# A change to a kernel

A Trainium2 kernel in raw Bass. Each change is traced through the code before it is run; then its result is given, and at the end why.

## The inputs

From the reference program:

~~~python
D_MODEL = 1024
BATCH = 1
SEQ = 512
DEPTH = 2
N_MIXERS = 2
N_NSA_LAYERS = (DEPTH + N_MIXERS - 1) // N_MIXERS
N_DIFF_LAYERS = DEPTH // N_MIXERS
REL_BUCKETS = 32
REL_MAX_DIST = 128
N_BIAS_MAPS = 16
NSA_HEADS = 16
NSA_GROUPS = 4
NSA_HPG = NSA_HEADS // NSA_GROUPS
NSA_HEAD_DIM = D_MODEL // NSA_HEADS
NSA_WIDTH = NSA_HEADS * NSA_HEAD_DIM
NSA_KV = NSA_GROUPS * NSA_HEAD_DIM
CMP_BLOCK = 32
CMP_STRIDE = 16
CMP_HIDDEN = 2 * NSA_HEAD_DIM
SEL_BLOCK = 64
SEL_TOPK = 8
WINDOW = 512
NSA_QBLOCK = 64
NSA_SPLIT_SIZES = [NSA_WIDTH] + [NSA_KV] * 6 + [3 * NSA_HEADS, NSA_WIDTH]
NSA_IN = sum(NSA_SPLIT_SIZES)
DIFF_HEADS = 8
DIFF_HALF = D_MODEL // (2 * DIFF_HEADS)
DIFF_VDIM = 2 * DIFF_HALF
DIFF_WIDTH = DIFF_HEADS * DIFF_VDIM
DIFF_IN = 4 * DIFF_WIDTH
DIFF_QBLOCK = 128
NEG = -1e30
BIG = 1e9
EPS = 1e-6
GRID_W = 64
NA_WIN_ROWS = 8
NA_WIN_COLS = 16
NA_HEADS = 16
NA_HEAD_DIM = D_MODEL // NA_HEADS
MLA_HEADS = 16
MLA_Q_RANK = 384
MLA_KV_RANK = 256
MLA_NOPE = 64
def setup_inputs(seed=0):
    out = dict(first_inputs(seed))
    for name, value in second_inputs(seed + 1).items():
        if name != "x":
            out[name + "_2"] = value
    return out
def setup_inputs(seed=0):
    import zlib
    import numpy as np
    out = dict(_drawn_inputs(seed))
    spreads = {}
    factors = {'diff_lambda_k1': 3.055,
     'diff_lambda_k2': 2.743,
     'norm_g_2': 6.584,
     'na_rpb_2': 8.0,
     'mla_q_norm_2': 8.0,
     'mla_kv_norm_2': 8.0,
     'ple_norm_2': 115.894}
    for name, (base, spread) in spreads.items():
        noise = np.random.default_rng([zlib.crc32(name.encode()), seed]).standard_normal(out[name].shape)
        drawn = base * np.exp(spread * noise) if base else spread * noise
        out[name] = __import__('jax').numpy.asarray(drawn.astype(out[name].dtype))
    for name, factor in factors.items():
        out[name] = (out[name] * factor).astype(out[name].dtype)
    return out
~~~

## The kernel

This version passes the check below. Parts that the changes do not touch are left out, as marked.

~~~python
from contextlib import ExitStack
import numpy as np
import concourse.bass as bass
from concourse import mybir
F32 = mybir.dt.float32
F32R = mybir.dt.float32r
ALU = mybir.AluOpType
ACT = mybir.ActivationFunctionType
AX = mybir.AxisListType.X
P = 128
D = 1024
T = 512
NT = T // P
KC = D // P
# ... lines 15 to 19 left out
HEADS = 16
# ... lines 21 to 31 left out
RUNS = {}
N_UNITS = 0
N_BLOCKS = 0
def _run(name, blocks, nks, width, mode, k0=0, parts=None):
# ... lines 36 to 38 left out
    RUNS[name] = dict(name=name, blocks=blocks, nks=nks, width=width, mode=mode, k0=k0, parts=parts,
                      unit=N_UNITS, block=N_BLOCKS, taker=taker,
# ... lines 41 to 70 left out
_run("mla_q", 3, (3,), 512, "features")
_run("mla_out", 2, (4, 4), 512, "tokens")
# ... lines 73 to 75 left out
def _program(nc, A, out):
    with ExitStack() as ctx:
        def sb(name, cols, dt=F32):
            return ctx.enter_context(nc.sbuf_tensor(name, [P, cols], dt))
        def sem(name):
            return ctx.enter_context(nc.semaphore(name))
        x = sb("x", NT * D)
        U_AT = (nc.sbuf_base + 31) // 32 * 32
        sb("u_place", KC * T)
        u_hi = nc.alloc_sbuf_tensor_at("u_hi", [P, KC * T], F32R, offset=U_AT)
        u_free = nc.alloc_sbuf_tensor_at("u_free", [P, KC * T], F32, offset=U_AT)
        U_LO_AT = (nc.sbuf_base + 31) // 32 * 32
        sb("u_low_place", KC * T)
        u_lo = nc.alloc_sbuf_tensor_at("u_lo", [P, KC * T], F32R, offset=U_LO_AT)
        u_low_free = nc.alloc_sbuf_tensor_at("u_low_free", [P, KC * T], F32, offset=U_LO_AT)
        gain = [sb(f"gain{b}", D) for b in range(2)]
# ... lines 92 to 102 left out
        SLOT, BEFORE, NTH = list(range(SLOTS)), [None] * SLOTS, [0] * SLOTS
        swapped = [RUNS[name]["unit"] + 1 for name in ("diff_out", "na_out")]
        for n in range(SLOTS, N_UNITS):
            late = n - RUNS["mla_out"]["unit"]
# ... lines 107 to 111 left out
        def ring(name, slot, part, cols, dt):
            return nc.alloc_sbuf_tensor_at(f"{name}{slot}", [P, cols], dt, offset=RING_AT + 4 * (2 * slot + part) * UNIT)
# ... lines 114 to 152 left out
        LAG = 3
        MLA_SCALE = (64 + ROPE) ** -0.5
        QH, QL, KH, KL, VH, VL = (n * KC * T for n in range(6))
        class Flow:
            def __init__(self, name, steps, branches, last=None, shift=1):
                self.name, self.list, self.steps, self.branches = name, steps, len(steps), branches
                self.groups, self.last, self.shift = self.steps // (2 * branches), last, shift
# ... lines 160 to 163 left out
                self.turned, self.high, self.low = sem(f"{name}_turned"), sem(f"{name}_high"), sem(f"{name}_low")
# ... lines 165 to 187 left out
        mla_flow = Flow("mla", full_steps(HEADS // 2), 1, "mla_q")
        def keys(f, i):
            return P * len(f.list[i][3])
        def p_map(f, i, m, n):
            s = i % 4
            home = w_free[SLOT[RUNS[f.name + "_out"]["unit"] + 2]]
            if f is na_flow:
                return home[:, s * T + m * 2 * P:s * T + m * 2 * P + n]
            return home[:, s * 2 * T + m * T:s * 2 * T + m * T + n]
        def stat_of(buf, i, m, count=1):
            c = (i % 4) * 2 + m
            return buf[:, c:c + count]
        def pt_step(f, i):
            return i + 2 if f is mla_flow else i
# ... lines 202 to 212 left out
        def strip_of(u, m, n):
            home = (gain[0], spare)[u % 2]
            return home[:, m * T + T - n:m * T + T]
# ... lines 216 to 227 left out
        mla_chain, final_chain = Chain(4, 0, pre=6), Chain(6, 0, pre=9)
        Y = 2 * KC * T
        def pairs_before(run):
            return sum(r["blocks"] for r in RUNS.values() if r["unit"] < run["unit"] and len(r["nks"]) == 2)
        def consumed(n):
            run = max((r for r in RUNS.values() if r["unit"] <= n), key=lambda r: r["unit"])
            i, a = divmod(n - run["unit"], len(run["nks"]))
# ... lines 235 to 240 stand in the diff
                sp.dma_start(w_raw[SLOT[n]][:], A["weights"][n]).then_inc(w_loaded[SLOT[n]], 16)
            for t in range(NT):
                sp.dma_start(x[:, t * D:(t + 1) * D], A["x"][t * P:(t + 1) * P]).then_inc(x_in[t], 16)
                if t == 0:
                    unit(0)
            unit(1)
# ... lines 247 to 256 stand in the diff
            for t in range(NT):
                sp.wait_ge(chain_normed, final_chain.n + t + 1)
                tile = bass.AP(out.tensor, 16 * t * D, [[D, 16], [GRID_W * D, 8], [1, D]])
                sp.dma_start(tile, at(final_chain.xn + t * D, D)).then_inc(out_written, 16)
            sp.wait_ge(out_written, 16 * NT)
        def piece(part, parts):
            return slice(part * UNIT // parts, (part + 1) * UNIT // parts)
        def split_high(act, n, part=0, parts=1):
            b = SLOT[n]
            act.wait_ge(w_loaded[b], 16 * (NTH[n] + 1))
            c = piece(part, parts)
            high = nc.scalar.activation(w_hi[b][:, c], w_raw[b][:, c], ACT.Copy)
            if part + 1 == parts:
                high.then_inc(w_high, 1)
        def split_low(pool, n, part=None, parts=4):
            b = SLOT[n]
            pool.wait_ge(w_high, n + 1)
            c = slice(0, UNIT) if part is None else piece(part, parts)
            low = nc.gpsimd.tensor_tensor(w_lo[b][:, c], w_raw[b][:, c], w_hi[b][:, c].bitcast(F32), ALU.subtract)
            if part in (None, parts - 1):
                low.then_inc(w_ready, 1)
        def next_unit(run, i, a):
            return run["unit"] + len(run["nks"]) * (i if run["parts"] == run["blocks"] else 0) + a + 2
# ... lines 280 to 286 left out
        def products(pe, run, i, a, j, banks=4, gated_by=None, between=None, base=0, chunks=None):
# ... lines 288 to 290 left out
            b = SLOT[run["unit"] + a + (0 if wide else u * i)]
# ... lines 292 to 315 left out
        def project_tensor(pe, name, banks=4, gated_by=None, only=None, between=None, begun=False, base=0):
            run = RUNS[name]
            u = len(run["nks"])
            for i in only or range(run["parts"]):
                for a in range(1 if begun else 0, u):
                    pe.wait_ge(w_ready, run["unit"] + (0 if run["parts"] > run["blocks"] else u * i) + a + 1)
# ... lines 322 to 330 left out
        def gated_half(pe, f):
            run = RUNS[f.name + "_out"]
            pe.wait_ge(w_ready, run["unit"] + 2)
            for j, chunks, last in ((0, (0, 1, 2), False), (1, (0, 1, 2), False), (0, (3,), True), (1, (3,), True),
                                    (2, None, True), (3, None, True)):
                mm = products(pe, run, 0, 1, j, gated_by=f, chunks=chunks)
                if last:
                    mm.then_inc(bank_done, 1)
        def begin_last(pe, f):
            run = RUNS[f.last]
            pe.wait_ge(w_ready, run["unit"] + 3)
# ... lines 342 to 344 left out
        def last_keys(pe, f, j):
            run = RUNS[f.last]
            pe.wait_ge(w_ready, run["unit"] + run["blocks"] * len(run["nks"]))
            products(pe, run, run["blocks"] - 1, len(run["nks"]) - 1, j, base=4).then_inc(bank_done, 1)
        def last_taken(f, j):
            return 4 + RUNS[f.last]["taken"] + 4 * (RUNS[f.last]["blocks"] - 1) + j + 1
        def last_place(f):
            return (QH, QL, MLA_SCALE) if f is mla_flow else (KH, KL, 1.0)
        def last_keys_high(act, f, j):
            high, _, scale = last_place(f)
            act.wait_ge(bank_done, 4 * (RUNS[f.last]["block"] + RUNS[f.last]["blocks"] - 1) + j + 1)
            at_ = high + (4 + j) * T
            nc.scalar.activation(split[:, at_:at_ + T], bank(4 + j), ACT.Copy, scale=scale).then_inc(split_hi, 1)
        def last_keys_low(dve, f, nth, j):
            high, low, scale = last_place(f)
            dve.wait_ge(split_hi, 4 * (nth + 1) + j + 1)
            hi_, lo_ = high + (4 + j) * T, low + (4 + j) * T
# ... lines 362 to 364 left out
        def project_pool(pool, name, ends=False):
            run = RUNS[name]
            for i in range(run["blocks"]):
                for a in range(len(run["nks"])):
                    if not (ends and i == run["blocks"] - 1 and a == len(run["nks"]) - 1):
                        split_low(pool, next_unit(run, i, a))
# ... lines 371 to 409 left out
        def split_features_act(high, scale=1.0):
            def take(i, j):
                at_ = high + j * T + i * 4 * T
                return nc.scalar.activation(split[:, at_:at_ + T], bank(j), ACT.Copy, scale=scale)
            return take
        def split_features_dve(name, nth, high, low, scale=1.0):
            def take(i, j):
                nc.vector.wait_ge(split_hi, 4 * (nth + i) + j + 1)
                hi_, lo_ = high + j * T + i * 4 * T, low + j * T + i * 4 * T
# ... lines 419 to 483 left out
        def load_gain(act, k):
            act.dma_start(gain[k % 2][:], bass.AP(A["gains"].tensor, k * D, [[0, P], [1, D]])).then_inc(gain_in[k % 2], 16)
# ... lines 486 to 508 left out
        def project_turning(pe, c, name, order):
            run = RUNS[name]
            for a, j, turning in order:
                pe.wait_ge(w_ready, run["unit"] + a + 1)
# ... lines 513 to 520 left out
        def project_by_tile(pe, name, gated_by, between):
            run = RUNS[name]
            for j in range(NT):
                for a in range(2):
                    pe.wait_ge(w_ready, run["unit"] + 2 + a + 1)
# ... lines 526 to 535 left out
        def square_x(act, c, t):
            if c is first_chain:
                act.wait_ge(x_in[t], 16)
            elif c in ple_chains:
                act.wait_ge(bank_free["dve"], 4 + RUNS[("na_out", "mla_out")[ple_chains.index(c)]]["taken"] + 4 + t + 1)
# ... lines 541 to 546 left out
        def high_tile(act, c, t):
            for h in range(2):
                act.wait_ge(chain_turned, c.two + 2 * t + h + 1)
                nc.scalar.activation(turned_chunks(u_hi, t, h), bank(turn_bank(t, h)).rearrange("p (c t) -> p c t", c=4),
                                     ACT.Copy).then_inc(chain_high, 1)
        def split_next(act, name, i, a):
            split_high(act, next_unit(RUNS[name], i, a))
        def split_next_low(pool, name, i, a):
            split_low(pool, next_unit(RUNS[name], i, a))
# ... lines 556 to 590 left out
        def chain_pool(pool, c, name):
# ... lines 592 to 595 left out
            nc.gpsimd.tensor_scalar(stat_col(Y_SUM, 0, NT), stat_col(Y_EARLY, 0, NT), EPS, None, ALU.add).then_inc(chain_y_sum, 1)
# ... lines 597 to 617 left out
        def add_y(dve, c, name, t):
# ... lines 619 to 621 left out
            nc.vector.scalar_tensor_tensor(out=x_tile(t, 0, D), in0=at(Y + t * D, D), scalar=stat_col(Y_RSTD, t),
                                           in1=x_tile(t, 0, D), op0=ALU.mult, op1=ALU.add).then_inc(chain_summed, 1)
        def norm_tile(dve, c, t):
            dve.wait_ge(chain_x_rstd, c.n + t + 1)
            nc.vector.scalar_tensor_tensor(out=at(c.xn + t * D, D), in0=x_tile(t, 0, D), scalar=stat_col(X_RSTD, t),
                                           in1=gain[c.pre % 2][:], op0=ALU.mult, op1=ALU.mult).then_inc(chain_normed, 1)
# ... lines 628 to 654 left out
        def begin(eng, f):
            run = RUNS[f.name + "_out"]
            eng.wait_ge(bank_free["dve"], 4 + run["taken"] - (4 if f.last else 0))
# ... lines 658 to 668 left out
        def first_output(pe, f, j):
            run = RUNS[f.name + "_out"]
            pe.wait_ge(w_ready, run["unit"] + 1)
# ... lines 672 to 675 left out
        def load_strips(act, f, u):
            if u >= 2:
                act.wait_ge(f.taken, 2 * 4 * f.branches * (u - 1))
            for m in range(2):
                if f is na_flow:
                    home, bias = near_bias(u, m), A["near"][2 * u + m]
                else:
                    home = (gain[0], spare)[u % 2][:, m * T:(m + 1) * T]
                    bias = A["strips"][2 * u + m if f is diff_flow else (2 * (u // 4) + m) * 4 + u % 4]
                act.dma_start(home, bias).then_inc(f.strip[u % 2], 16)
# ... lines 686 to 698 left out
        def diff_tensor(pe, f):
# ... lines 700 to 711 left out
            def turn(i):
# ... lines 713 to 716 left out
                if i >= 2:
                    pe.wait_ge(f.low, i - 1)
# ... lines 719 to 721 left out
            def values(d):
                u = f.list[2 * d][0]
                pe.wait_ge(f.low, 2 * d + 2)
# ... lines 725 to 759 left out
        def diff_vector(dve, f):
            def score(i):
# ... lines 762 to 767 left out
                for m in range(2):
                    dve.wait_ge(f.scored, 2 * i + m + 1)
                    nc.vector.tensor_tensor_reduce(
                        out=p_map(f, i, m, n), in0=score_bank(i, m, n), in1=strip_of(u, m, n), scale=-1.0, scalar=BIG,
                        op0=ALU.add, op1=ALU.min, accum_out=stat_of(neg_max, i, m)).then_inc(f.taken, 1)
# ... lines 773 to 778 left out
            def combine(i):
                n = keys(f, i)
                dve.wait_ge(diff_scaled, i + 1)
                nc.vector.scalar_tensor_tensor(out=p_map(f, i, 0, n), in0=p_map(f, i, 1, n), scalar=stat_of(inv, i, 0),
                                               in1=p_map(f, i, 0, n), op0=ALU.mult, op1=ALU.add).then_inc(f.p, 1)
            def low(i):
                n = keys(f, i)
                dve.wait_ge(f.high, i + 1)
                if i >= 4:
                    dve.wait_ge(f.pv, i // 2 - 1)
                c = pt_cols(i, 0, n)
                nc.vector.tensor_tensor(u_lo[:, c], bank(4 + i % 2, n), u_hi[:, c].bitcast(F32), ALU.subtract).then_inc(f.low, 1)
# ... lines 791 to 816 left out
        def diff_scalar(act, f):
            def high(i):
                n = keys(f, i)
                act.wait_ge(f.turned, i + 1)
                if i >= 4:
                    act.wait_ge(f.pv, i // 2 - 1)
                nc.scalar.activation(u_hi[:, pt_cols(i, 0, n)], bank(4 + i % 2, n), ACT.Copy).then_inc(f.high, 1)
# ... lines 824 to 833 left out
            for i in range(f.steps + LAG + 5):
# ... lines 835 to 845 left out
                if 0 <= i - LAG < f.steps:
                    high(i - LAG)
                if 8 <= i < 12:
                    split_high(act, RUNS["diff_out"]["unit"] + 1, i - 8, 4)
        LOW_STEPS = (12, 15, 16, 19, 20, 23, 24, 27)
        def diff_pool(pool, f):
# ... lines 852 to 855 left out
            def root_heads(d):
                pool.wait_ge(head_sum, 2 * d + 2)
                for r in range(2):
                    pool.wait_ge(head_square, 2 * d + r + 1)
                    nc.gpsimd.tensor_scalar(head_stat(1, d, r), head_stat(0, d, r), 1.0 / P, head_eps(2 * d + r), ALU.mult, ALU.add)\
# ... lines 861 to 864 left out
            def split_heads(d):
                u, h, _, _ = f.list[2 * d]
                o = head_out_place(d).rearrange("p (r c) -> p r c", r=4)
                high_, low_ = (split[:, part + u * T:part + (u + 1) * T].rearrange("p (c r) -> p r c", r=8)[:, 4 * h:4 * h + 4, :]
                               for part in (QH, QL))
# ... lines 870 to 873 left out
            for i in range(f.steps + LAG + 5):
                if i < f.steps:
                    square_sum(i)
                if i in LOW_STEPS:
                    split_low(pool, RUNS["diff_out"]["unit"] + 1, LOW_STEPS.index(i), 8)
# ... lines 879 to 884 left out
        QP_SLOT = SLOT[RUNS["mla_out"]["unit"] + 1]
        q_rope, k_rope = (w_hi[QP_SLOT], w_lo[QP_SLOT]), (spare_r[:, 0:T], spare_r[:, T:2 * T])
        N_PCT, N_VZ, N_CK, N_PC, N_REP, N_OUT = 16384, 18432, 20480, 20608, 20608, 22656
        def out_place(f):
            if f is na_flow:
                return spare[:, 0:2 * T]
            return at(N_OUT, 2 * T) if f is nsa_flow else gain[1][:, 0:2 * T]
# ... lines 892 to 894 left out
        def score_products(f, i, m):
# ... lines 896 to 902 left out
            first, last = f.list[i][3][0], f.list[i][3][-1]
            def moving(b):
                if f is na_flow and last > first + 1:
                    c = split[rows, b + first * P:b + first * P + 1]
                    return bass.AP(c.tensor, c.offset, [c.ap[0], [(last - first) * P, 2], [1, P]])
                return split[rows, b + first * P:b + first * P + n]
            return [(split[rows, a + q:a + q + P], moving(b)) for a, b in ((QL, kh), (QH, kl), (QH, kh))]
        def rotary_products(f, i, m):
            u, qt = f.list[i][0], f.list[i][2]
            r, c = 64 * m + 32 * (u % 2), (u // 2) * T + qt * P
            return [(q_rope[a][r:r + 32, c:c + P], k_rope[b][r:r + 32, :]) for a, b in ((1, 0), (0, 1), (0, 0))]
# ... lines 914 to 924 left out
        def bias_of(f, i, m):
            n = keys(f, i)
            if f is mla_flow:
# ... lines 928 to 932 left out
        def near_bias(u, m):
            if u % 2 == 0:
                return gain[m][:]
            return w_raw[SLOT[RUNS["na_out"]["unit"] + 2]][:, m * D:(m + 1) * D]
# ... lines 937 to 942 left out
        def pair_tensor(pe, f):
            B = f.branches
            def scores(i):
# ... lines 946 to 950 left out
                for nth in range(3):
                    for m in range(2):
                        mm = nc.tensor.matmul(score_place(f, i, m), *products[m][nth], start=(nth == 0),
                                              stop=(nth == 2 and f is not mla_flow))
                        if nth == 2 and f is not mla_flow:
                            mm.then_inc(f.scored, 1)
            def rotary_scores(steps):
                for i in steps:
                    if i % 8 == 0:
                        pe.wait_ge(rope_q_lo, i // 8 + 1)
# ... lines 961 to 966 left out
            def turn(i):
# ... lines 968 to 970 left out
                for m in range(2):
                    pe.wait_ge(f.p, 2 * i + m + 1)
                    if i >= 1:
                        pe.wait_ge(f.low, 2 * i + m - 1)
                    elif f.last:
# ... lines 976 to 979 left out
            def values(d, m):
                g, br = d // B, d % B
                u, h = f.list[2 * d][0], f.list[2 * d][1]
                pe.wait_ge(f.low, 4 * d + m + 3)
                if m == 0 and br == 0 and g >= 2:
                    pe.wait_ge(f.out_sum, 2 * g - 2)
                if f.last and m == 0 and g < 2:
# ... lines 987 to 1001 left out
                    for place in (N_PC, N_PCT):
                        c = place + kv * T + 2 * h * P
                        mm = nc.tensor.matmul(o, split[:, N_VZ + (kv * 4 + j) * P:N_VZ + (kv * 4 + j + 1) * P],
                                              split[:, c:c + 2 * P], start=False, stop=False, skip_group_check=True)
                mm.then_inc(f.pv, 1)
            for i in range(-f.shift, f.steps + LAG + 2 - f.shift, 2):
# ... lines 1008 to 1014 stand in the diff
                if i == f.steps + 2 - f.shift:
                    first_output(pe, f, 0 if f.shift else 1)
                if 0 <= i - LAG < f.steps:
                    turn(i - LAG)
                if f.last and i == LAG:
                    last_keys(pe, f, LAG)
# ... lines 1021 to 1032 left out
        def pair_vector(dve, f):
            B = f.branches
            def score(i):
                u, n = f.list[i][0], keys(f, i)
                if f is not mla_flow and i % (4 * B) == 0:
# ... lines 1038 to 1040 left out
                for m in range(2):
                    dve.wait_ge(f.scored, 2 * i + m + 1)
                    nc.vector.tensor_tensor_reduce(
                        out=p_map(f, i, m, n), in0=score_bank(i, m, n), in1=bias_of(f, i, m), scale=-1.0,
                        scalar=BIG, op0=ALU.add, op1=ALU.min, accum_out=stat_of(neg_max, i, m)).then_inc(f.taken, 1)
# ... lines 1046 to 1048 left out
            def low(i):
                n = keys(f, i)
                for m in range(2):
                    dve.wait_ge(f.high, 2 * i + m + 1)
                    c = pt_cols(pt_step(f, i), m, n)
                    nc.vector.tensor_tensor(u_lo[:, c], bank(4 + m, n), u_hi[:, c].bitcast(F32), ALU.subtract).then_inc(f.low, 1)
            def add_out(g):
# ... lines 1056 to 1058 left out
                for m in range(2):
                    nc.vector.tensor_tensor(sum_place(f, g, slice(64 * m, 64 * m + 64)),
                                            psum[0:64, 6 + g % 2, m * 2 * P:(m + 1) * 2 * P],
                                            out_place(f)[64:P, m * 2 * P:(m + 1) * 2 * P], ALU.add).then_inc(f.out_sum, 1)
            for i in range(f.steps + LAG + 5):
                if f.last and i in (1, LAG):
                    last_keys_low(dve, f, 20 if f is mla_flow else 14, i // 2)
                if f.last and i == LAG + 1:
                    inverse(LAG - 1)
                    inverse(LAG)
                    last_keys_low(dve, f, 20 if f is mla_flow else 14, 2)
                if 0 <= i - LAG - 1 < f.steps:
                    low(i - LAG - 1)
                j = i - LAG - 5 - 2 * (B - 1)
                if j >= 0 and j % (2 * B) == 0:
                    add_out(j // (2 * B))
                if 0 <= i - 2 < f.steps and not (f.last and i in (LAG + 1, LAG + 2)):
# ... lines 1076 to 1085 stand in the diff
                    rope_low_part(dve, i - 3)
                if f.last and i == LAG + 1:
                    last_keys_low(dve, f, 20 if f is mla_flow else 14, 3)
        def pair_scalar(act, f):
            B = f.branches
            def high(i):
                n = keys(f, i)
                for m in range(2):
                    act.wait_ge(f.turned, 2 * i + m + 1)
                    if i >= 4 and m == 0:
                        act.wait_ge(f.pv, 2 * (i // 2 - 1))
                    nc.scalar.activation(u_hi[:, pt_cols(pt_step(f, i), m, n)], bank(4 + m, n), ACT.Copy).then_inc(f.high, 1)
            def low_out(g):
                act.wait_ge(f.pv, 2 * B * (g + 1))
                if f is mla_flow and g == 0:
                    act.wait_ge(rope_q_lo, 4)
                if g >= 1:
                    act.wait_ge(f.out_sum, 2 * g)
                nc.scalar.activation(out_place(f)[64:P, 0:T], psum[64:P, 6 + g % 2, :], ACT.Copy).then_inc(f.low_out, 1)
            if f is na_flow:
                used, count = consumed(BEFORE[RUNS["na_out"]["unit"] + 2])
                act.wait_ge(used, count)
                load_strips(act, f, 1)
            for i in range(f.steps + LAG + 4):
                if 0 <= i - 1 < f.steps:
                    exps(act, f, i - 1)
                    if f is not mla_flow and i % (4 * B) == 0 and i // (4 * B) + 1 < HEADS // 2:
                        load_strips(act, f, i // (4 * B) + 1)
                if f is mla_flow and i == 4:
                    rope_high_part(act, 2)
                    rope_high_part(act, 3)
                if f is mla_flow and 10 <= i < 14:
                    split_high(act, RUNS["mla_out"]["unit"], i - 10, 4)
                if f.last and i in (1, LAG):
                    last_keys_high(act, f, i // 2)
                if f.last and i == LAG + 1:
                    last_keys_high(act, f, 2)
                    high(0)
                    last_keys_high(act, f, 3)
                if (1 if f.last else 0) <= i - LAG < f.steps:
                    high(i - LAG)
                if i == (f.steps if f is na_flow else f.steps + LAG - 1) and f is not nsa_flow:
                    split_high(act, RUNS[f.name + "_out"]["unit"] + 1)
# ... lines 1129 to 1135 left out
        def in_columns(part, u, h, n):
            o = split[:, part + u * T:part + (u + 1) * T]
# ... lines 1138 to 1144 left out
        def pair_pool(pool, f):
# ... lines 1146 to 1168 left out
            for i in range(2, f.steps + LAG + 5):
# ... lines 1170 to 1173 left out
                if f is mla_flow and 16 <= i < 24:
                    split_low(pool, RUNS["mla_out"]["unit"], i - 16, 8)
                if f is mla_flow and i == f.steps + LAG + 2:
                    split_low(pool, RUNS["mla_out"]["unit"] + 1)
# ... lines 1178 to 1181 left out
                if f is na_flow and i in (f.steps, f.steps + 2):
                    for part in range(i - f.steps, i - f.steps + 2):
                        split_low(pool, RUNS["na_out"]["unit"] + 1, part)
# ... lines 1185 to 1218 left out
        def first_pool(pool):
            pool.wait_ge(dve_step, 1)
            root_x(pool, first_chain, 0)
            split_low(pool, 0, 0)
            root_x(pool, first_chain, 1)
            for part in (1, 2, 3):
                split_low(pool, 0, part)
            root_x(pool, first_chain, 2)
            root_x(pool, first_chain, 3)
            split_low(pool, 1)
# ... lines 1229 to 1236 left out
        def setup_rows_vector(dve):
            dve.wait_ge(const_in, 16 * 3)
            for k in range(2):
                nc.vector.tensor_tensor_reduce(
                    out=at(ROWS + k * 64, 64), in0=at(LAMBDAS + 128 * k, 64), in1=at(LAMBDAS + 128 * k + 64, 64),
                    scale=1.0, scalar=0.0, op0=ALU.mult, op1=ALU.add, accum_out=neg_lam[:, k:k + 1]).then_inc(lam_sum, 1)
# ... lines 1243 to 1246 left out
            done("dve", nc.vector.tensor_scalar(neg_lam[:, 0:1], neg_lam[:, 0:1], -LAMBDA_INIT, None, ALU.add))
# ... lines 1248 to 1261 left out
        def compress_blocks_vector(dve):
            dve.wait_ge(cmp_in, 32)
            dve.wait_ge(bank_free["dve"], 4 + RUNS["nsa_k"]["taken"] + 4)
            for g in range(4):
# ... lines 1266 to 1268 left out
                nc.vector.tensor_tensor(dst[:, :, 2 * (g % 2) + g // 2, :], src,
                                        pos.unsqueeze(2).to_broadcast([P, 32, CMP]), ALU.add).then_inc(cmp_x, 1)
        def compress_blocks_scalar(act):
            act.wait_ge(cmp_x, 4)
            for q in range(4):
                nc.scalar.activation(x_part(q, 0), x_quarter(q), ACT.Copy).then_inc(cmp_hi, 1)
# ... lines 1275 to 1279 left out
        def compress_hidden_tensor(pe, a):
# ... lines 1281 to 1283 left out
            pe.wait_ge(w_ready, run["unit"] + 1)
# ... lines 1285 to 1329 left out
        def compress_heads_scalar(act):
            act.wait_ge(cmp_kv, 1)
            for half in range(2):
                nc.scalar.activation(key_part(half, 0), key_bank(half), ACT.Copy).then_inc(cmp_hi, 1)
# ... lines 1334 to 1359 left out
        def gates_turned_scalar(act):
            act.wait_ge(gates_turned, 1)
            nc.scalar.activation(gate[:], bank(3, NT * GATES), ACT.Copy).then_inc(bank_free["act"], 1)
# ... lines 1363 to 1426 left out
        def compress_turn_scalar(act):
            for g in range(4):
                act.wait_ge(cmp_pct, g + 1)
                nc.scalar.activation(split[:, N_PCT + g * T:N_PCT + (g + 1) * T], bank(4 + g), ACT.Copy).then_inc(cmp_pct_high, 1)
# ... lines 1431 to 1438 left out
        def ple_tensor(pe, c, nth):
# ... lines 1440 to 1442 left out
            for i in range(2):
                pe.wait_ge(w_ready, run["unit"] + 1)
# ... lines 1445 to 1451 left out
        def residual_scalar(act, c, nth):
            name, proj = ("na_out", "mla_out")[nth], RUNS[f"ple{nth}_proj"]
            act.wait_ge(p_in, 16 * (nth + 1))
            nc.scalar.activation(split[:, PHI:PHI + 2 * T], at(PIN, 2 * T), ACT.Copy).then_inc(p_hi, 1)
            split_next(act, name, 0, 1)
            split_next(act, name, 1, 0)
            def take_p(i, j):
                act.wait_ge(bank_done, 4 * (proj["block"] + i) + j + 1)
                nc.scalar.activation(at(PP + j * D + i * 512), bank(j), ACT.Copy).then_inc(bank_free["act"], 1)
# ... lines 1461 to 1549 left out
        def gate_vector(dve, c, nth):
            run = RUNS[f"ple{nth}_gate"]
            def take(i, j):
# ... lines 1553 to 1556 left out
                nc.vector.tensor_tensor(dst, dst, at(SIG + j * 512), ALU.add).then_inc(e_used, 1)
# ... lines 1558 to 1569 left out
        def gate_pool(pool, c, nth):
            n = RUNS[f"ple{nth}_gate"]["unit"] + 2
            split_low(pool, n)
            split_low(pool, n + 1)
# ... lines 1574 to 1579 left out
            split_low(pool, n + 2, 0)
            split_low(pool, n + 2, 1)
            root_x(pool, c, 1)
            pool.wait_ge(chain_normed, c.n + 2)
            split_low(pool, n + 2, 2)
            split_low(pool, n + 2, 3)
            root_x(pool, c, 2)
            root_x(pool, c, 3)
            split_low(pool, n + 3)
        COS, SIN = gain[0][:, 0:T], gain[0][:, T:2 * T]
# ... lines 1590 to 1594 left out
        def load_rope(act):
            act.wait_ge(chain_normed, mla_chain.n + NT)
            act.dma_start(gain[0][:], A["rope"]).then_inc(rope_in, 16)
# ... lines 1598 to 1602 left out
        lat_turned, lat_high, lat_low = (sem(f"lat_{n}") for n in ("turned", "high", "low"))
# ... lines 1604 to 1610 left out
        def latent_roots(pool):
            pool.wait_ge(lat_square, 2 * NT)
            for s, (lo, n) in enumerate(LATENT):
                c = slice(L_MEAN + 4 * s, L_MEAN + 4 * s + 4)
                nc.gpsimd.tensor_scalar(stat[:, c], stat[:, L_SQUARE + 4 * s:L_SQUARE + 4 * s + 4], 1.0 / n, EPS, ALU.mult, ALU.add)\
# ... lines 1616 to 1619 left out
        def latent_scale(dve):
            wait_gain(dve, 7)
            dve.wait_ge(lat_rstd, 1)
            for t in range(NT):
                for s, (lo, n) in enumerate(LATENT):
                    nc.vector.scalar_tensor_tensor(
                        out=at(LXN + t * 640 + lo, n), in0=at(CQ + t * CROW + lo, n),
                        scalar=stat[:, L_RSTD + 4 * s + t:L_RSTD + 4 * s + t + 1], in1=gain[1][:, lo:lo + n],
# ... lines 1628 to 1638 left out
        def latent_place(t, s, low):
            if s == 0:
                return (u_lo if low else u_hi)[:].rearrange("p (c t) -> p c t", c=KC)[:, 0:3, t * P:(t + 1) * P]
            c = LATENT_LO if low else LATENT_HI
# ... lines 1643 to 1646 left out
        def latent_high(act, t):
            for s in range(2):
                act.wait_ge(lat_turned, 2 * t + s + 1)
                nc.scalar.activation(latent_place(t, s, False), latent_bank(t, s), ACT.Copy).then_inc(lat_high, 1)
# ... lines 1651 to 1657 left out
        def rope_keys_vector(dve):
# ... lines 1659 to 1667 left out
            nc.vector.tensor_tensor(at(ROPE_TMP).rearrange("p (t r c) -> p t r c", t=NT, r=4),
                                    by_tile(ROPE_COS).unsqueeze(2).to_broadcast(four),
                                    by_tile(ROPE_SIN).unsqueeze(2).to_broadcast(four), ALU.add).then_inc(rope_keys, 1)
        def rope_keys_tensor(pe):
            pe.wait_ge(rope_keys, 1)
            for t in range(NT):
                tr = nc.tensor.transpose(psum[:, 7, t * P:(t + 1) * P], at(ROPE_TMP + t * P, P), ident[:])
            tr.then_inc(rope_turned, 1)
        def rope_keys_split(dve):
            dve.wait_ge(rope_turned, 1)
# ... lines 1678 to 1730 stand in the diff
            halves = split_features_dve("mla_q", 20, QH, QL, MLA_SCALE)
            def low(j):
                dve.wait_ge(bank_done, 4 * (run["block"] + 1) + j + 1)
                halves(0, j).then_inc(bank_free["dve"], 1)
            for j in range(NT):
                dve.wait_ge(rope_raw, j + 1)
                nc.vector.scalar_tensor_tensor(out=cos_place(j), in0=bank(j), scalar=MLA_SCALE, in1=COS,
# ... lines 1738 to 1752 stand in the diff
            turn_tile(pe, first_chain, 0)
            turn_tile(pe, first_chain, 1)
            project_turning(pe, first_chain, "nsa_v", HALF_BY_HALF)
            project_tensor(pe, "nsa_k")
            compress_hidden_tensor(pe, 0)
            project_tensor(pe, "nsa_q0")
            compress_hidden_tensor(pe, 1)
# ... lines 1760 to 1786 left out
            ple_tensor(pe, ple_chains[0], 0)
            gate_tensor(pe, ple_chains[0], "ple0_gate", mla_chain)
            project_turning(pe, mla_chain, "mla_cq", TWO_TO_TURN)
            project_tensor(pe, "mla_ckv")
            project_tensor(pe, "mla_z", only=(0,), between={(0, 0, 2): lambda: rope_keys_tensor(pe)})
            project_tensor(pe, "mla_z", only=(1,), between={(1, 1, j): (lambda j: lambda: latent_turn(pe, j))(j) for j in range(NT)})
            pe.wait_ge(lat_low, 2 * NT)
# ... lines 1794 to 1799 stand in the diff
            project_tensor(pe, "mla_out", gated_by=mla_flow, only=(1,))
            ple_tensor(pe, ple_chains[1], 1)
            gate_tensor(pe, ple_chains[1], "ple1_gate", None)
        @block.scalar
        def _(act):
            setup_scalar(act)
# ... lines 1806 to 1812 left out
            project_scalar(act, "nsa_k", lambda i, j: nc.scalar.activation(split[:, KH + j * T:KH + (j + 1) * T], bank(j), ACT.Copy),
# ... lines 1814 to 1899 left out
            pair_scalar(act, mla_flow)
            load_gain(act, 8)
            split_next(act, "mla_out", 0, 0)
            act.wait_ge(mla_flow.gated, 2 * KC)
# ... lines 1904 to 1909 left out
        def _(pool):
# ... lines 1911 to 1922 left out
            project_pool(pool, "na_k", ends=True)
            pair_pool(pool, na_flow)
            residual_pool(pool, ple_chains[0], 0)
            gate_pool(pool, mla_chain, 0)
            project_pool(pool, "mla_cq")
            project_pool(pool, "mla_ckv")
# ... lines 1929 to 1935 stand in the diff
        @block.vector
        def _(dve):
            setup_vector(dve)
            first_vector(dve)
            setup_rows_vector(dve)
            project_vector(dve, "nsa_v", split_heads_dve(0, by_group), halves=True)
# ... lines 1942 to 1978 left out
            pair_vector(dve, mla_flow)
# ... lines 1980 to 2019 left out
def _units(w, run):
    units = []
    for i in range(run["blocks"]):
        k = 0
        for nk in run["nks"]:
            part = w[k * P:(k + nk) * P, i * run["width"]:(i + 1) * run["width"]]
            u = np.zeros((P, UNIT), w.dtype)
            u[:, :nk * run["width"]] = part.reshape(nk, P, run["width"]).transpose(1, 0, 2).reshape(P, -1)
# ... lines 2028 to 2030 left out
def _layout(inputs):
# ... lines 2032 to 2042 left out
    mats["diff_out"], mats["na_out"], mats["mla_out"] = f["diff_w_out"][0], f["na_w_out_2"][0], f["mla_w_out_2"][0]
# ... lines 2044 to 2048 left out
    mats["mla_q"] = np.concatenate([q[:, stacked, 64:96].reshape(Q_RANK, 512), q[:, :, :64].reshape(Q_RANK, D)], 1)
# ... lines 2050 to 2086 left out
~~~

## The check

Each version is built for the chip and then run in the instruction-level simulator with its race detector on. The run must end, and the outputs must be finite and agree with the reference within bounds. A version can fail by a data race, a semaphore race, a deadlock, NaN or inf, wrong values, a read of memory that it has not written, or a refusal by the build. The simulator fills memory that was never written with NaN and refuses most reads of bytes that still belong to an earlier tile.

## Change 1, to the kernel above

~~~diff
--- before.py
+++ after.py
@@ -235,6 +235,18 @@
             if a + 1 < len(run["nks"]):
                 return w_used, pairs_before(run) + i + 1
             return bank_done, 4 * (run["block"] + (i if run["parts"] == run["blocks"] else run["parts"] - 1)) + 4
+        rope_raw, rope_swapped, rope_sin = sem("rope_raw"), [sem(f"rope_swapped{p}") for p in range(2)], sem("rope_sin")
+        rope_cos, rope_sum = sem("rope_cos"), sem("rope_sum")
+        rope_q_hi, rope_q_lo = sem("rope_q_hi"), sem("rope_q_lo")
+        def raw_place(j, n=1):
+            return u_low_free[:, (4 + j) * T:(4 + j + n) * T]
+        def swap_halves(sp, pair):
+            sp.wait_ge(rope_raw, 2 * pair + 2)
+            home = u_free[:, 6 * T:8 * T] if pair else gain[1][:]
+            for g in range(4):
+                for s in range(2):
+                    to, of = 32 * g + 16 * s, 32 * g + 16 * (1 - s)
+                    sp.dma_start(home[to:to + 16, :], raw_place(2 * pair, 2)[of:of + 16, :]).then_inc(rope_swapped[pair], 16)
         @block.sync
         def _(sp):
             def unit(n):
@@ -247,10 +259,15 @@
             unit(2)
             for n in range(SLOTS, N_UNITS):
                 used, count = consumed(BEFORE[n])
-                sp.wait_ge(used, count)
+                if n != RUNS["mla_out"]["unit"]:
+                    sp.wait_ge(used, count)
                 for f in (nsa_flow, diff_flow, na_flow, mla_flow):
                     if n == RUNS[f.name + "_out"]["unit"] + 2:
                         sp.wait_ge(f.turned, f.steps * (1 if f is diff_flow else 2))
+                if n == RUNS["mla_out"]["unit"]:
+                    swap_halves(sp, 0)
+                    swap_halves(sp, 1)
+                    sp.wait_ge(used, count)
                 if n == RUNS["mla_out"]["unit"] + 1:
                     sp.wait_ge(mla_flow.scored, 2 * mla_flow.steps)
                 unit(n)
@@ -1008,7 +1025,9 @@
                 steps = [n for n in (i, i + 1) if 0 <= n < f.steps]
                 for n in steps:
                     scores(n)
-                if f.last and i <= LAG:
+                if f is mla_flow and i < LAG:
+                    last_keys(pe, f, (i + 1) // 2 + 1)
+                elif f.last and f is not mla_flow and i <= LAG:
                     last_keys(pe, f, (i + 1) // 2)
                 if f is mla_flow:
                     rotary_scores(steps)
@@ -1076,10 +1095,7 @@
                     inverse(i - 2)
                 if i < f.steps:
                     score(i)
-                if f is mla_flow and i == 1:
-                    rope_sin_part(dve, 2)
-                    rope_sin_part(dve, 3)
-                if f is mla_flow and i == 2:
+                if f is mla_flow and i == 0:
                     rope_add(dve, 2)
                     rope_add(dve, 3)
                 if f is mla_flow and i in (5, 6):
@@ -1678,53 +1694,40 @@
             nc.vector.tensor_scalar(k_rope[0], bank(7), 1.0, None, ALU.mult).then_inc(rope_high, 1)
             dve.wait_ge(rope_high, 1)
             nc.vector.tensor_tensor(k_rope[1], bank(7), k_rope[0].bitcast(F32), ALU.subtract).then_inc(rope_high, 1)
-        rope_raw, rope_swapped, rope_sin = sem("rope_raw"), sem("rope_swapped"), sem("rope_sin")
-        rope_cos, rope_sum = sem("rope_cos"), sem("rope_sum")
-        rope_q_hi, rope_q_lo = sem("rope_q_hi"), sem("rope_q_lo")
-        def raw_place(j, n=1):
-            return u_low_free[:, (4 + j) * T:(4 + j + n) * T]
         def swapped_place(j):
+            return gain[1][:, j * T:(j + 1) * T] if j < 2 else u_free[:, (4 + j) * T:(5 + j) * T]
+        def sum_of(j):
             return gain[1][:, j % 2 * T:(j % 2 + 1) * T]
         def cos_place(j):
             return u_low_free[:, 3 * T:4 * T] if j == 3 else u_free[:, 3 * T:4 * T] if j == 2 else u_free[:, (4 + j) * T:(5 + j) * T]
-        def swap_halves(act, pair):
-            act.wait_ge(rope_raw, 2 * pair + 2)
-            for g in range(4):
-                for s in range(2):
-                    to, of = 32 * g + 16 * s, 32 * g + 16 * (1 - s)
-                    act.dma_start(gain[1][to:to + 16, :], raw_place(2 * pair, 2)[of:of + 16, :]).then_inc(rope_swapped, 16)
         def rope_high_part(act, j):
             act.wait_ge(rope_sum, j + 1)
-            nc.scalar.activation(q_rope[0][:, j * T:(j + 1) * T], swapped_place(j), ACT.Copy).then_inc(rope_q_hi, 1)
+            nc.scalar.activation(q_rope[0][:, j * T:(j + 1) * T], sum_of(j), ACT.Copy).then_inc(rope_q_hi, 1)
         def rope_low_part(dve, j):
             dve.wait_ge(rope_q_hi, j + 1)
-            nc.vector.tensor_tensor(q_rope[1][:, j * T:(j + 1) * T], swapped_place(j), q_rope[0][:, j * T:(j + 1) * T].bitcast(F32),
+            nc.vector.tensor_tensor(q_rope[1][:, j * T:(j + 1) * T], sum_of(j), q_rope[0][:, j * T:(j + 1) * T].bitcast(F32),
                                     ALU.subtract).then_inc(rope_q_lo, 1)
         def rope_sin_part(dve, j):
-            dve.wait_ge(rope_swapped, 16 * 8 * (j // 2 + 1))
+            dve.wait_ge(rope_swapped[j // 2], 16 * 8)
             nc.vector.tensor_tensor(swapped_place(j), swapped_place(j), SIN, ALU.mult).then_inc(rope_sin, 1)
         def rope_add(dve, j):
             dve.wait_ge(rope_cos, j + 1)
             dve.wait_ge(rope_sin, j + 1)
-            nc.vector.tensor_tensor(swapped_place(j), swapped_place(j), cos_place(j), ALU.add).then_inc(rope_sum, 1)
+            nc.vector.tensor_tensor(sum_of(j), swapped_place(j), cos_place(j), ALU.add).then_inc(rope_sum, 1)
         def mla_q_scalar(act):
             run = RUNS["mla_q"]
             for j in range(NT):
                 act.wait_ge(bank_done, 4 * run["block"] + j + 1)
                 nc.scalar.activation(raw_place(j), bank(j), ACT.Copy, scale=MLA_SCALE).then_inc(rope_raw, 1)
-                if j == 1:
-                    swap_halves(act, 0)
             split_next(act, "mla_q", 0, 0)
             def high(j):
                 act.wait_ge(bank_done, 4 * (run["block"] + 1) + j + 1)
                 nc.scalar.activation(split[:, QH + j * T:QH + (j + 1) * T], bank(j), ACT.Copy, scale=MLA_SCALE).then_inc(split_hi, 1)
             high(0)
+            high(1)
+            high(2)
             rope_high_part(act, 0)
             rope_high_part(act, 1)
-            high(1)
-            act.wait_ge(rope_q_lo, 2)
-            swap_halves(act, 1)
-            high(2)
             high(3)
         def mla_q_vector(dve):
             run = RUNS["mla_q"]
@@ -1738,15 +1741,18 @@
                                                op0=ALU.mult, op1=ALU.mult).then_inc(rope_cos, 1)
                 dve.wait_ge(rope_cos, j + 1)
                 dve.sem_inc(bank_free["dve"], 1)
+            low(0)
             for j in range(2):
                 rope_sin_part(dve, j)
+            low(1)
             for j in range(2):
                 rope_add(dve, j)
-            low(0)
+            low(2)
             for j in range(2):
                 rope_low_part(dve, j)
-            for j in range(1, NT):
-                low(j)
+            low(3)
+            rope_sin_part(dve, 2)
+            rope_sin_part(dve, 3)
         @block.tensor
         def _(pe):
             setup_tensor(pe)
@@ -1794,6 +1800,7 @@
             for name in ("mla_k", "mla_v"):
                 project_tensor(pe, name)
             project_tensor(pe, "mla_q", only=(0, 1))
+            last_keys(pe, mla_flow, 0)
             begin(pe, mla_flow)
             pair_tensor(pe, mla_flow)
             project_tensor(pe, "mla_out", gated_by=mla_flow, only=(0,), begun=True)
@@ -1929,7 +1936,8 @@
             latent_roots(pool)
             for name in ("mla_z", "mla_k", "mla_v"):
                 project_pool(pool, name)
-            split_next_low(pool, "mla_q", 0, 0)
+            for part in range(8):
+                split_low(pool, RUNS["mla_q"]["unit"] + 2, part, 8)
             pair_pool(pool, mla_flow)
             residual_pool(pool, ple_chains[1], 1)
             gate_pool(pool, final_chain, 1)
~~~

### Trace

1. The hunks in order.
   - Setup: the rope semaphores, `raw_place` and `swap_halves` move up. `rope_swapped` becomes two semaphores. Pair 1 now lands in `u_free[:, 6T:8T]`.
   - Sync: before unit `mla_out`, both swaps are issued, and `wait_ge(used, count)` comes after them.
   - `pair_tensor`: `last_keys` runs one place earlier for mla.
   - `pair_vector`: `rope_sin_part(2/3)` leaves, and `rope_add(2/3)` moves to i == 0.
   - Rope helpers: `swapped_place`, new `sum_of`, new order in `mla_q_scalar` and `mla_q_vector`.
   - Tensor block: `last_keys(pe, mla_flow, 0)` before `begin`.
   - Pool: `split_low` of `mla_q` unit+2 in 8 parts.

2. Bytes in the u buffers (T = 512). Raw 0..3 lie in u_lo 4T..8T. Cos 0 and 1 lie in u_hi 4T..6T, cos 2 in u_hi 3T..4T, cos 3 in u_lo 3T..4T. The q latents lie in chunks 0..2 of u_hi and u_lo. The new home is u_hi 6T..8T, which overlaps none of these.

3. Can an earlier reader of u_hi 6T..8T still be active when the pair 1 DMA writes? `swap_halves(sp, 1)` waits `rope_raw >= 4`. That increment follows `bank_done` of the fourth bank of `mla_q` block 0. Matmuls complete in program order by the Trainium skill's TensorE page, so `mla_z`, `mla_k` and `mla_v` are finished, wherever the kv latents are kept. Closed.

4. Can a later writer hit 6T..8T too soon? In `pair_scalar` at i = 4, `rope_high_part(act, 2)` and `(act, 3)` wait `rope_sum >= 3` and `>= 4`. They stand before `high(0)` and `high(1)` in that trip. `rope_sum` reaches 4 when both new adds have read `swapped_place(2)`, `swapped_place(3)` and the cos values. So whichever columns `pt_cols` gives (its lines are left out), the Scalar engine's writes come after those reads.
   For u_lo, the Vector engine's first flow `low` is at i = 4. The same engine has by then passed `wait_ge(rope_swapped[1], 128)` and `[0]`, so the DMA reads of raw 0..3 have ended.

5. Semaphore counts. Each pair issues 4 x 2 = 8 DMAs of 16, total 128, and `rope_sin_part` waits `16 * 8` on its own pair's semaphore. The skill's DMA page warns that an intermediate value says nothing when DMAs share a semaphore. Here only the full total is awaited, and pair 1 cannot fill pair 0's count. `rope_sin` and `rope_sum` are raised in order j = 0, 1, 2, 3 and waited at j+1.

6. gain[1]. Pair 0 is written by DMA, multiplied in place, then summed in place by `rope_add(0/1)`. `rope_add(2)` writes `sum_of(2)` = gain[1][0:T] at i = 0. Could `rope_high_part(0)` or `(1)` on the Scalar engine still be reading there? The Vector engine ran `rope_low_part(0)` and `(1)`, which wait `rope_q_hi >= 1` and `>= 2`, so both reads are done. Its own reads precede the write, and `rope_add(2)` waits `rope_sin >= 3`, raised by `rope_sin_part(2)`, which the Vector engine issues after `rope_low_part(0)` and `(1)`. The removed `act.wait_ge(rope_q_lo, 2)` guarded the old second swap into gain[1], and no swap DMA goes there a second time now.
   The earlier reader of gain[1] is `latent_scale`. The q latents it scales feed the `mla_q` matmuls through the turn and split, with `wait_ge(lat_low, 2 * NT)` on the tensor side, so `rope_raw >= 2` lies behind it. Afterwards `low_out` for g = 0 waits `rope_q_lo >= 4`.

7. Does SP block something it must feed? At n = `mla_out` it first waits `rope_raw >= 2`, then 4. Those come from `mla_q` block 0, whose units are below n. Unit `mla_q`+2, needed by `split_next(act, "mla_q", 0, 0)`, is loaded before this trip. The used wait after the swaps may need `last_keys` results, and nothing in the swap depends on it. No cycle there.

8. Scalar against Vector order. Scalar: raw 0..3, split unit+2, high 0, 1, 2, rope_high 0, 1, high 3. Vector: cos 0..3, low 0, sin 0, 1, low 1, add 0, 1, low 2, rope_low 0, 1, low 3, sin 2, 3. `low(2)` needs high 2, which precedes rope_high 0. rope_high 0 needs add 0, which needs cos 0..3, sin 0, 1, low 0, low 1 and the first swap. low 3 needs high 3, which needs rope_high 1, which needs add 1. Every edge points backwards.

9. Are q_rope bytes in QP_SLOT written earlier than before? `rope_high_part(0)` now follows high(2) instead of high(0), so it is later relative to the readers of the weights. The slot permutation lines are left out, but the order only tightens.

10. `last_keys` by hand. j = 0 is before `begin`. At i = -1, (0)//2+1 = 1. At i = 1, 2. At i = 3 the `i < LAG` test fails and the `elif` excludes mla, and `i == LAG` gives 3. All four are issued once, in order, so `bank_done` values 4*(block+2)+1..4 stay matched.
    Banks are 4, 5, 6, 7. Does the early j = 0 overwrite a live bank 4? `begin` waits for frees of the projection banks, which with base 0 and four banks are 0..3. The earlier latent transposes are covered by `lat_low >= 2*NT`, awaited on the tensor engine before `mla_k`. Bank 6 is written at i = 1 instead of 3. `turn(0)` starts at i = 3 on banks 4 and 5, and the first values come after that. Bank 7 keeps its time. The inner waits of `products` are left out; a wait on the block 1 banks would be met by Vector's `low`, which does not need these matmuls.

11. Would last_keys(0) block? It waits `w_ready >= unit+3`, which Pool raises at part 7 of `split_low(..., part, 8)`. Only `parts - 1` increments, so once. The slices cover UNIT completely, and Pool waits `w_high`, raised by Scalar before high(0).

12. At i = 0 Vector runs score(0), then both adds. score(0) needs the rotary products, whose `rope_q_lo >= 1` is raised in `mla_q_vector`. `rope_add(2/3)` need `rope_cos >= 4` and `rope_sin >= 4`, raised earlier on the same engine. The SIN reads of `rope_sin_part(2/3)` come earlier than before, and COS and SIN in gain[0] are still read ahead of the later `load_gain(act, 8)`.

13. Legality: home and raw are F32 slices of 16 partitions by 1024 columns, the same shape on both sides. SP may issue plain DMAs. One semaphore is added, and the total is not printed in full.

14. Weighing: the riskiest new access is the pair 1 DMA into u_hi 6T..8T. It is closed in front by `rope_raw >= 4` and behind by the `rope_sum` waits at i = 4. The early bank 4 write rests on `lat_low`. No fault was found; what remains is the unprinted part of `products` and the semaphore total. The forecast is that the version passes.

Verdict before the run: it passes the check (chance of passing: 85 in 100).

### Result

The version passed the check. It also gave the right result on a Trainium2 chip.

## Why change 1 passed

A near version failed with a semaphore race:

~~~text
SemaphoreRace: DVE (I-15875) waits for semaphore $207 rope_swapped >= 128, which can be met by SP (I-235) (incremented it to 16), SP (I-236) (incremented it to 32), SP (I-237) (incremented it to 48), SP (I-238) (incremented it to 64), SP (I-239) (incremented it to 80), SP (I-240) (incremented it to 96), SP (I-241) (incremented it to 112), SP (I-242) (incremented it to 128) and also by SP (I-239) (incremented it to 80), SP (I-240) (incremented it to 96), SP (I-241) (incremented it to 112), SP (I-242) (incremented it to 128), SP (I-244) (incremented it to 144), SP (I-245) (incremented it to 160), SP (I-246) (incremented it to 176), SP (I-247) (incremented it to 192): on hardware the wait may p [cut]
~~~

From that version to this one:

~~~diff
--- before.py
+++ after.py
@@ -236,5 +236,5 @@
                 return w_used, pairs_before(run) + i + 1
             return bank_done, 4 * (run["block"] + (i if run["parts"] == run["blocks"] else run["parts"] - 1)) + 4
-        rope_raw, rope_swapped, rope_sin = sem("rope_raw"), sem("rope_swapped"), sem("rope_sin")
+        rope_raw, rope_swapped, rope_sin = sem("rope_raw"), [sem(f"rope_swapped{p}") for p in range(2)], sem("rope_sin")
         rope_cos, rope_sum = sem("rope_cos"), sem("rope_sum")
         rope_q_hi, rope_q_lo = sem("rope_q_hi"), sem("rope_q_lo")
@@ -247,5 +247,5 @@
                 for s in range(2):
                     to, of = 32 * g + 16 * s, 32 * g + 16 * (1 - s)
-                    sp.dma_start(home[to:to + 16, :], raw_place(2 * pair, 2)[of:of + 16, :]).then_inc(rope_swapped, 16)
+                    sp.dma_start(home[to:to + 16, :], raw_place(2 * pair, 2)[of:of + 16, :]).then_inc(rope_swapped[pair], 16)
         @block.sync
         def _(sp):
@@ -1709,5 +1709,5 @@
                                     ALU.subtract).then_inc(rope_q_lo, 1)
         def rope_sin_part(dve, j):
-            dve.wait_ge(rope_swapped, 16 * 8 * (j // 2 + 1))
+            dve.wait_ge(rope_swapped[j // 2], 16 * 8)
             nc.vector.tensor_tensor(swapped_place(j), swapped_place(j), SIN, ALU.mult).then_inc(rope_sin, 1)
         def rope_add(dve, j):
~~~

The easiest place to break was the counting of the swap DMAs. SP now issues `swap_halves(sp, 0)` and `swap_halves(sp, 1)` back to back, and between them stands only `sp.wait_ge(rope_raw, 2 * pair + 2)`, which does not wait for pair 0 to land. Each pair makes 8 DMAs of 16, 128 in all. With one shared semaphore the near version's wait for 128 could be met by increments of both pairs. The message shows it: besides I-235 to I-242, the set I-239 to I-242 with I-244 to I-247 is listed, the latter counted as 144 to 192.

The rule is in the message and on the skill's DMA page: two DMAs in flight on one semaphore can fill each other's count. The code that keeps it right is the list `[sem(f"rope_swapped{p}") for p in range(2)]`, `.then_inc(rope_swapped[pair], 16)` and `dve.wait_ge(rope_swapped[j // 2], 16 * 8)`: each wait asks for the full total of its own semaphore.

Before the change the removed `act.wait_ge(rope_q_lo, 2)` stood before the second swap. It lay behind `rope_sin_part` of pair 0, so pair 0's 128 had already been consumed. The new home `u_free[:, 6 * T:8 * T]` frees the data from that wait, and the split semaphore frees the count.

The trace in hindsight. The forecast was right. Step 5 decided it: 4 x 2 x 16 = 128 per pair, with separate semaphores.

Step 4's "stand before `high(0)` and `high(1)` in that trip" is right: with `f.last` set, `high(0)` is issued at i == LAG + 1 = 4, and `high(1)` at i = 1 + LAG = 4 too, so both are in trip 4, after the rope parts. Step 11's "`w_ready >= unit+3`" is right: 3 blocks of one unit.

Step 10 rested on left-out lines for the inside of `products` and on a guess that `lat_low` frees bank 4, and step 9 on the slot permutation. The passing run settles these for the simulator, and the chip run gave right values. Step 13's semaphore total is settled by the build.

To carry over. When a change lets two groups of DMAs be in flight together by removing the wait between them, check that each group awaited alone has its own completion semaphore and that the wait asks for that group's full total; a shared semaphore is safe if every wait on it asks for the total of both groups.
